# A change to a kernel

A Trainium2 kernel in raw Bass. Each change is traced through the code before it is run; then its result is given, and at the end why.

## The inputs

From the reference program:

~~~python
D_MODEL = 1024
BATCH = 1
SEQ = 512
DEPTH = 2
DEC_BATCH = 8
DEC_SEQ = 1
PAST_LEN = 1024
PAGE_SIZE = 128
HEAD_DIM = 64
ROT_DIM = HEAD_DIM // 4
ROPE_THETA = 500000.0
NSA_HEADS = 8
NSA_GROUPS = 2
NSA_HPG = NSA_HEADS // NSA_GROUPS
CMP_STRIDE = 16
CMP_BLOCK = 2 * CMP_STRIDE
SEL_BLOCK = 64
TOP_N = 16
WINDOW = 512
SB_HEADS = 4
FOX_HEADS = 4
FORGET_BIAS_INIT = 3.0
Q_BLOCK = 128
NSA_W = NSA_HEADS * HEAD_DIM
NSA_KV_W = NSA_GROUPS * HEAD_DIM
SB_W = SB_HEADS * HEAD_DIM
FOX_W = FOX_HEADS * HEAD_DIM
N_IN = NSA_W + 6 * NSA_KV_W + 3 * NSA_HEADS + 3 * SB_W + 3 * FOX_W + FOX_HEADS + 3 * D_MODEL
D_FF = ((8 * D_MODEL + 3 * 256 - 1) // (3 * 256)) * 256
SEL_FORCE_SCORE = 1.0e4
NEG_INF = -1.0e30
RMS_EPS = 1e-6
kernel_name = 'nsa_stickbreak_fox_hybrid_step'
~~~

The reference program's inputs, by name, type and shape:

~~~text
x_prompt: float32 [1, 512, 1024]
x_sample: float32 [8, 1, 1024]
cache_nsa_cmp_kv: float32 [2, 80, 128, 2, 2, 64]
cache_nsa_sel_kv: float32 [2, 80, 128, 2, 2, 64]
cache_sb_kv: float32 [2, 80, 128, 2, 4, 64]
cache_fox_kv: float32 [2, 80, 128, 2, 4, 64]
cache_fox_logf: float32 [2, 80, 128, 4]
state_nsa_win_kv: float32 [2, 8, 512, 2, 2, 64]
page_table: int32 [8, 8]
norm_mix_g: float32 [2, 1024]
norm_ffn_g: float32 [2, 1024]
norm_final_g: float32 [1024]
w_in: float32 [2, 1024, 5916]
b_forget: float32 [2, 4]
cmp_pos: float32 [2, 32, 64]
w_cmp_k: float32 [2, 2048, 64]
w_cmp_v: float32 [2, 2048, 64]
w_up_nsa: float32 [2, 512, 1024]
w_up_sb: float32 [2, 256, 1024]
w_up_fox: float32 [2, 256, 1024]
w_out: float32 [2, 1024, 1024]
w_ffn_gate: float32 [2, 1024, 2816]
w_ffn_up: float32 [2, 1024, 2816]
w_ffn_down: float32 [2, 2816, 1024]
~~~

## The kernel

This version passes the check below. Parts that the changes do not touch are left out, as marked.

~~~python
import concourse.bass as bass
from concourse import mybir
from contextlib import ExitStack
import numpy as np
P = 128
D = 1024
KD = D // P
SEQ, NS = 512, 8
T = SEQ + NS
H2 = T // 2
TT = SEQ // P
DEPTH = 2
PAST, PAGE = 1024, 128
NPG = PAST // PAGE
NPOOL = NS * NPG * 5 // 4
DH = 64
G = 2
STRIDE, CBLK = 16, 32
NCP = SEQ // STRIDE - 1
NCS = PAST // STRIDE - 1
NBLK = PAST // 64
WIN = 512
DFF = 2816
NF = DFF // P
N_IN = 5916
NEG = -1.0e30
EPS = 1e-6
SCALE = DH ** -0.5
CMPK, CMPV, SELK, SELV, WINK, WINV, SBQ, SBK, SBV, FXQ, FXK, FXV = 4, 5, 6, 7, 8, 9, 10, 12, 14, 16, 18, 20
NT = 22
QTILES = (0, 1, 2, 3, SBQ, SBQ + 1, FXQ, FXQ + 1)
ROPE = (0, 1, 2, 3, CMPK, SELK, WINK)
NAT = (CMPK, CMPV, SELK, SELV, WINK, WINV, SBK, SBK + 1, SBV, SBV + 1, FXK, FXK + 1, FXV, FXV + 1)
NATV = (SELV, WINV, SBV, SBV + 1, FXV, FXV + 1)
# ... lines 35 to 41 stand in the diff
    _c += _w
NCONST = _c
NKEEP = CONST["mcausal"][0]
CHUNKS = ([("in", c) for c in range(6)] + [("cmp", 0)]
          + [x for h in range(2) for x in [("up", h)] + [("mg", h, b) for b in range(3)]]
          + [("out", 0), ("out", 1)] + [("ffn", j) for j in range(NF // 2)]
          + [("down", n, h) for n in range(4) for h in range(2)])
RING = 3
NCH = len(CHUNKS)
assert NCH % RING == 0
UNITS = ([("cmp", b, h) for b in range(NS) for h in range(2)] + [("selk", b, 0) for b in range(NS)]
         + [("wink", b, 0) for b in range(NS)]
         + [(k, b, h) for b in range(NS) for h in range(2) for k in ("fxk", "sbk")]
         + [u for b in range(NS) for u in [("selv", b, 0)] + [(k, b, h) for h in range(2) for k in ("fxv", "sbv")] + [("winv", b, 0)]])
NU = len(UNITS)
USLOTS = 6
NKU = UNITS.index(("selv", 0, 0))
KSTEPS = {"cmp": 2, "selk": 2, "wink": 1, "fxk": 2, "sbk": 2}
UT = (4, 5, 6, 7, 8, 9, 12, 13)
ACT_CHAIN, DVE_CHAIN = 12, 85
PAIRS = [("nsa", t) for t in range(4)] + [("fox", 0), ("fox", 1)]
SOFT = [(p, br) for p in range(4) for br in ("cmp", "sel", "win")] + [(4, "fox"), (5, "fox")]
ITEMS = [(u, i) for u in range(len(SOFT)) for i in range(TT)]
TURNS = [(u, j) for u in UNITS[2 * NS:NKU] for j in range(KSTEPS[u[0]])]
# ... lines 66 to 73 left out
def in_order():
    dec = [("sc", 0), ("sc", 1), ("sc", 2)]
    last = {u[0]: n for n, (u, j) in enumerate(TURNS) if u[0][0] != "p"}
    done = {last["selk"]: 0, last["wink"]: 1}
    for n in range(len(TURNS) - 2):
        dec.append(("turn_s", n))
        if n:
# ... lines 81 to 83 left out
            if n - 3 in done:
                dec.append(("weigh_s", done[n - 3]))
    n = len(TURNS) - 2
    dec += [("score_s", n - 1), ("news", 2), ("soft", 2), ("zs", 0)]
    val = [("weigh_s", 2), ("zs", 1), ("turn_s", n), ("zs", 2), ("turn_s", n + 1), ("zs", 3)]
    val += [("value_s", u) for u in range(NKU, NU)]
# ... lines 90 to 115 left out
        self.more = more
def w_dmas(ch):
    return {"cmp": 2, "up": 4, "ffn": 2}.get(ch[0], {("in", 0): 8, ("in", 2): 2}.get(ch, 1))
def u_dmas(u):
    return {"cmp": 4, "selk": 8, "selv": 8, "wink": 1, "winv": 1}.get(u[0], 4)
def layer_counts():
    items = len(ITEMS)
    ksteps = CMPT + len(TURNS)
    c = dict(sq_ready=2 * KD, sq_used=2 * KD, rs_ready=2, h_ready=2 * KD, x_upd=2 * KD,
             proj_ps=NT, proj_ev=NT, rot_ps=len(ROPE), rope_done=len(ROPE), nat_ps=len(NAT), nat_ev=len(NAT),
             new_ps=1, new_ev=1, gate_ps=1, gate_ev=1, gate_sig=1, lf_abs=1, lf_ln=1, lf_done=1, cum_ps=1, cum_ev=1,
             sig_dma=32, lf_in=16 * NS * NPG, out_dma=16 * (2 * len(NAT) + 2), q_ev=1, new_ready=1,
             ck_ps=1, ck_ev=1, cvt_ps=1, cvt_ev=1,
             kt_ps=ksteps, kt_ev=ksteps, cs_ps=8, cs_ev=8, cvs_ps=2, cvs_ev=2, wv_in=32, cmp_zero=2,
             s_ps=items, nm_ready=items, exp_done=items, rr_ready=items, p_scaled=items, pt_ps=2 * items,
             pt_ev_a=items, pt_ev_d=items, pv_done=len(SOFT), o_ev=8,
             sbz_ps=4, sb_ln=4, sb_sp=4, sbc_ps=4, sb_w=4, sb_pv=4,
# ... lines 133 to 139 stand in the diff
    f32, bf16, i32 = mybir.dt.float32, mybir.dt.bfloat16, mybir.dt.int32
    ALU, ACT, AX = mybir.AluOpType, mybir.ActivationFunctionType, mybir.AxisListType
    PER = layer_counts()
    ctx = ExitStack()
    with ctx:
        def sb(name, shape, dt=f32):
            return ctx.enter_context(nc.sbuf_tensor(name, shape, dt))
        xT = sb("xT", [P, KD, T])
        hT = sb("hT", [P, KD, T])
        PT = sb("PT", [P, NT, T])
        ring = sb("ring", [P, RING, 4096])
        ARENA = 6500
        arena = sb("arena", [P, ARENA])
        units = sb("units", [P, USLOTS, 1024])
        vnat = sb("vnat", [P, len(NATV), TT, P])
        cst = sb("cst", [P, NKEEP])
        maskb = sb("maskb", [P, 4 * P], bf16)
# ... lines 157 to 176 left out
        LF = sb("LF", [P, NPG, NS, 4])
# ... lines 178 to 184 left out
        pgt = sb("pgt", [1, NS * NPG], i32)
# ... lines 186 to 189 left out
        ps = ctx.enter_context(nc.psum_tensor("ps", [P, 8, 512], f32))
        def ar(at, *shape):
            n = int(np.prod(shape))
            v = arena[:, at:at + n]
            if len(shape) == 1:
                return v
            names = "abcd"[:len(shape)]
            return v.rearrange(f"p ({' '.join(names)}) -> p {' '.join(names)}", **dict(zip(names, shape)))
        posn = ar(5120, DEPTH, G, DH)[0:CBLK]
        sq, rs, rinv = ar(0, 2, T), ar(2 * T, T), ar(3 * T, T)
        ropet, knat, natS = ar(0, T), ar(T, len(NATV) + 2, TT * P), ar(T + 7 * 512 + 512, len(NAT), P)
        KC = ar(0, 2, 2, PAST)
        cvT = ar(4096, 2, NCS)
        WC = [ring[:, 2 * j, :].rearrange("p (l e) -> p l e", l=CBLK) for j in range(2)]
        PTb = ring[:, 0, :].rearrange("p (a b c) -> p a b c", a=2, b=TT)
        Pb = ring[:, 2, 0:2048].rearrange("p (a b c) -> p a b c", a=2, b=2)
        zt, spb, wb = (ring[:, 0, i * 1280:(i + 1) * 1280] for i in range(3))
# ... lines 207 to 212 stand in the diff
        sg = [vnat[:, :, :, :].rearrange("p a b c -> p (a b c)")[:, i * T:(i + 1) * T] for i in range(2)]
        dg = ar(4372, 3, 64)[0:64]
        DM, pcT, t17 = ar(4564, 160)[0:NS], ar(4724, 64)[0:64], ar(4788, 4, 20)[0:64]
        UP = ar(0, 12, T)
        fs = ar(0, 2, T)
        def C(name, rows=P):
            a, n = CONST[name]
            return cst[0:rows, a:a + n]
        identb, mcausal, mstrict, mcmpb = (maskb[:, i * P:(i + 1) * P] for i in range(4))
        ident, rot = C("ident"), C("rot")
        o0 = CONST["upper"][0]
        cum_fwd = cst[:, o0:o0 + 4 * P]
        o1 = CONST["ones"][0]
        cum_bwd = cst[:, o1:o1 + 8 * P]
        sems = {}
        for name in list(PER) + ["const_in", "const_ok", "xt_ps", "xt_in", "y_ps", "y_ev", "y_dma", "win_dma", "pg_in",
                                 "post_ps", "dve_chain", "act_chain", "init_z"] \
                + [f"w{i}" for i in range(RING)] + [f"u{i}" for i in range(USLOTS)]:
            sems[name] = ctx.enter_context(nc.semaphore(name))
        CREDIT = {"down_ps": PER["down_ps"], "v_used": PER["v_used"]}
# ... lines 233 to 246 left out
        def at(eng, name, l, n):
            assert n >= 1, name
            return count(eng, l, PER[name], n + CREDIT.get(name, 0) + BASE.get(name, 0))
        def apart(eng):
            value = regs[eng.engine]["value"]
            eng.reg_add(value, value, 1)
            eng.reg_mul(value, value, 2)
# ... lines 254 to 268 left out
        for n, u in enumerate(UNITS):
# ... lines 270 to 274 left out
        for n, u in enumerate(UNITS):
            if n < 2 * NS:
                unit_read.append(("kt_ps", 8 * (n // 4) + 4 + n % 4 + 1))
            elif n < NKU:
                unit_read.append(("kt_ps", CMPT + TURN_OF[u, KSTEPS[u[0]] - 1] + 1))
            else:
                unit_read.append(("v_used", n - NKU + 1))
# ... lines 282 to 285 left out
        def unit_in(eng, l, u):
            n = UNITS.index(u)
# ... lines 288 to 295 left out
        def _(sp):
# ... lines 297 to 299 left out
            dma(ar(0, TT, D), A["x_prompt"][0].rearrange("(t p) d -> p t d", p=P)).then_inc(sems["const_in"], 16)
            dma(ar(TT * D, D)[0:NS], A["x_sample"].rearrange("b s d -> (b s) d")).then_inc(sems["const_in"], 16)
# ... lines 302 to 315 left out
            def load_chunk(l, n):
# ... lines 317 to 323 left out
                def put(at, k, cols, src):
                    dma(slot[:, at:at + k * cols].rearrange("p (k n) -> p k n", k=k), src).then_inc(sem, 16)
# ... lines 326 to 334 left out
                elif ch[0] == "in":
                    c0 = (0, 512, 1024, 1304, 1816, 2328)[ch[1]]
                    put(0, KD, 512, w_in[:, :, c0:c0 + 512])
                elif ch[0] == "cmp":
                    compression(l, "w_cmp_k", slot, sem)
                elif ch[0] == "mg":
                    c0 = 2844 + ch[2] * D + ch[1] * 512
                    put(0, KD, 512, w_in[:, :, c0:c0 + 512])
                elif ch[0] == "up":
                    cs = slice(ch[1] * 512, ch[1] * 512 + 512)
# ... lines 345 to 352 left out
                elif ch[0] == "out":
                    put(0, KD, 512, A["w_out"][l].rearrange("(k p) n -> p k n", p=P)[:, :, ch[1] * 512:ch[1] * 512 + 512])
                elif ch[0] == "ffn":
                    for j, w in enumerate(("w_ffn_gate", "w_ffn_up")):
                        put(j * 2048, KD, 256, A[w][l].rearrange("(k p) n -> p k n", p=P)[:, :, ch[1] * 256:ch[1] * 256 + 256])
                else:
                    put(0, NF // 2, 256, A["w_ffn_down"][l].rearrange("(h k p) n -> h p k n", h=2, p=P)[ch[2]][:, :, ch[1] * 256:ch[1] * 256 + 256])
            page_regs = [sp.alloc_register(f"pages{i}") for i in range(NS * NPG // 2)]
            page_reg = sp.alloc_register("page")
            held = set()
            def load_unit(l, n):
                kind, b, h = UNITS[n]
# ... lines 365 to 370 left out
                def pages_known(first, n):
                    for k in range(first // 2, (first + n) // 2):
                        if k not in held:
                            held.add(k)
# ... lines 375 to 378 left out
                def rows(name):
# ... lines 380 to 384 left out
                if kind == "selk":
                    pages_known(b * NPG, NPG)
                    first = page(b * NPG)
                    if b == 0:
                        sp.wait_ge(sems["new_ready"], at(sp, "new_ready", Layer(0), 1))
                    for i in range(b * NPG, (b + 1) * NPG):
                        pg = page(i) if i > b * NPG else first
                        dma(LFP[i:i + 1, :], rows("cache_fox_logf")[bass.ds(l * NPOOL + pg, 1)]).then_inc(sems["lf_in"], 16)
                if kind in ("wink", "winv"):
                    c0 = 0 if kind == "wink" else P
# ... lines 395 to 397 left out
                else:
                    name, c0, cols = {"cmp": ("cache_nsa_cmp_kv", 0, 256), "selk": ("cache_nsa_sel_kv", 0, 128),
                                      "selv": ("cache_nsa_sel_kv", 128, 128), "fxk": ("cache_fox_kv", 0, 256),
                                      "fxv": ("cache_fox_kv", 256, 256), "sbk": ("cache_sb_kv", 0, 256),
                                      "sbv": ("cache_sb_kv", 256, 256)}[kind]
                    k = 1024 // cols
                    pages_known(b * NPG + h * k, k)
                    first = page(b * NPG + h * k)
                    free()
                    for j in range(k):
                        pg = page(b * NPG + h * k + j) if j else first
                        dma(slot[:, j * cols:(j + 1) * cols], rows(name)[l * NPOOL + pg][:, c0:c0 + cols]).then_inc(sem, 16)
            with sp.Fori(0, DEPTH) as l:
# ... lines 411 to 421 left out
                for n in range(USLOTS, NU):
# ... lines 423 to 427 left out
        def _(pe):
            mm = nc.tensor.matmul
            def tp(o, i, n):
                return nc.tensor.transpose(o, i, ident[0:n, 0:n])
            pe.sem_inc(sems["down_ps"], PER["down_ps"])
            pe.sem_inc(sems["v_used"], PER["v_used"])
            pe.wait_ge(sems["const_in"], 16 * 12)
            for k in range(KD):
                if k >= 2:
                    pe.wait_ge(sems["x_upd"], k - 1)
                for t in range(TT):
                    tp(ps[:, 2 * (k % 2), t * P:(t + 1) * P], ar(0, TT, D)[:, t, k * P:(k + 1) * P], P)
                tp(ps[:, 2 * (k % 2) + 1, 0:NS], ar(TT * D, D)[0:NS, k * P:(k + 1) * P], NS).then_inc(sems["xt_ps"], 1)
# ... lines 441 to 443 left out
            def norm(l, w):
                pe.wait_ge(sems["x_upd"], count(pe, l, PER["x_upd"], w * KD + KD - 2))
                for k in range(KD):
                    pe.wait_ge(sems["sq_ready"], at(pe, "sq_ready", l, w * KD + k + 1))
                    mm(ps[:, 0, 0:H2], C("ones")[:, 0:P], sq[:, k % 2, 0:H2], start=k == 0, stop=k == KD - 1)
                    mm(ps[:, 1, 0:H2], C("ones")[:, 0:P], sq[:, k % 2, H2:T], start=k == 0, stop=k == KD - 1).then_inc(sems["sq_used"], 1)
            def tile(b, pairs):
                n = len(pairs)
                for k, (w, a) in enumerate(pairs):
                    mm(ps[:, b, 0:H2], w, a[:, 0:H2], start=k == 0, stop=k == n - 1)
                    last = mm(ps[:, b + 1, 0:H2], w, a[:, H2:T], start=k == 0, stop=k == n - 1)
                return last
            def project(l):
                def post(i):
                    pe.wait_ge(sems["proj_ev"], at(pe, "proj_ev", l, i + 1))
                    if i in ROPE:
# ... lines 460 to 465 left out
                        mm(ps[:, 5, 0:H2], rot, PT[:, i, H2:T], start=True, stop=True).then_inc(sems["rot_ps"], 1)
# ... lines 467 to 477 left out
                for i in range(NT):
# ... lines 479 to 483 left out
                    for k in range(KD):
# ... lines 485 to 487 left out
                        last = mm(ps[:, 2 * (i % 2) + 1, 0:H2], w[:, k, j * P:(j + 1) * P], hT[:, k, H2:T], start=k == 0, stop=k == KD - 1)
                    last.then_inc(sems["proj_ps"], 1)
                    if i == WINV:
# ... lines 491 to 494 left out
                        for k in range(KD):
                            last = mm(ps[0:NS, 4, 264:292], hT[:, k, SEQ:T], w[:, k, 256:284], start=k == 0, stop=k == KD - 1)
# ... lines 497 to 504 left out
                for n, i in enumerate(NAT):
                    last = tp(ps[0:NS, n // 4, n % 4 * P:(n % 4 + 1) * P], PT[:, i, SEQ:T], P)
                last.then_inc(sems["new_ps"], 1)
            def cumulate(l):
                pe.wait_ge(sems["lf_done"], at(pe, "lf_done", l, 1))
                for t in range(TT):
                    last = mm(ps[0:4, 4, t * P:SEQ], lfn[:, t, :], cum_fwd[:, 0:SEQ - t * P], start=t == 0, stop=True, skip_group_check=True)
                last.then_inc(sems["cum_ps"], 1)
            def compress(l):
# ... lines 514 to 550 left out
                for q in range(4):
# ... lines 552 to 560 left out
                    apart(pe)
# ... lines 562 to 566 left out
            def heads(idx):
                kind, t = PAIRS[idx]
                return t if kind == "nsa" else FXQ + t
            def scores(l, n):
# ... lines 571 to 575 left out
                for hh in range(2):
                    r = slice(hh * DH, (hh + 1) * DH)
                    o = ps[:, hh, :]
                    q = PT[r, qt, i * P:(i + 1) * P]
                    if br == "cmp":
                        mm(o[:, 0:NCP], q, ckP[r, 0, 0:NCP], start=True, stop=True, skip_group_check=True)
                        last = mm(o[:, 0:NCP], identb, mcmpb[:, i * 32:i * 32 + NCP], start=False, stop=True, skip_group_check=True)
                        continue
                    kt = {"sel": SELK, "win": WINK}.get(br) or FXK + idx - 4
                    w = (i + 1) * P
                    mm(o[:, 0:w], q, PT[r, kt, 0:w], start=True, stop=True, skip_group_check=True)
                    if br == "fox":
                        h = 2 * (idx - 4) + hh
                        mm(o[:, 0:w], C("onehot", 4)[:, h * P:(h + 1) * P], ncum[:, 0:w], start=False, stop=True, skip_group_check=True)
                    last = mm(o[:, i * P:w], identb, mcausal, start=False, stop=True, skip_group_check=True)
# ... lines 591 to 605 left out
            def values(l, u):
# ... lines 607 to 612 left out
                for hh in range(2):
                    r = slice(hh * DH, (hh + 1) * DH)
                    o = ps[r, 3, :]
                    if br == "cmp":
                        last = mm(o, cvP[0:NCP, r], PTb[0:NCP, hh, 0, :], start=True, stop=True, skip_group_check=True)
                        continue
                    v = {"sel": 0, "win": 1}.get(br)
                    v = idx if v is None else v
                    for j in range(TT):
                        last = mm(o[:, j * P:SEQ], vnat[:, v, j, r], PTb[:, hh, j, j * P:SEQ], start=br == "fox" and j == 0,
                                  stop=True, skip_group_check=True)
# ... lines 624 to 626 left out
            def stick(l, hd):
                f, hh = hd // 2, hd % 2
                r = slice(hh * DH, (hh + 1) * DH)
# ... lines 630 to 634 left out
                for j in (0, 1, 3, 2):
                    w = SEQ - j * P
                    mm(zp[:, ZO[j]:ZO[j] + w], PT[r, SBK + f, j * P:(j + 1) * P], PT[r, SBQ + f, j * P:SEQ], start=j != 3, stop=True, skip_group_check=True)
                    last = mm(zp[:, ZO[j]:ZO[j] + P], identb, mstrict, start=False, stop=True, skip_group_check=True)
                last.then_inc(sems["sbz_ps"], 1)
            def behind(l, hd):
                pe.wait_ge(sems["sb_sp"], at(pe, "sb_sp", l, hd + 1))
                for j in range(TT):
                    w = SEQ - j * P
                    last = mm(zp[:, ZO[j]:ZO[j] + w], C("nupper"), spb[:, ZO[j]:ZO[j] + w], start=False, stop=True, skip_group_check=True)
                    for i in range(j + 1, TT):
                        w = SEQ - i * P
                        o = ZO[j] + (i - j) * P
                        last = mm(zp[:, o:o + w], C("nones"), spb[:, ZO[i]:ZO[i] + w], start=False, stop=True, skip_group_check=True)
                last.then_inc(sems["sbc_ps"], 1)
            def stick_v(l, hd):
                f, hh = hd // 2, hd % 2
                r = slice(hh * DH, (hh + 1) * DH)
# ... lines 653 to 655 left out
                for j in range(TT):
                    w = SEQ - j * P
                    last = mm(ps[r, 3, j * P:SEQ], vnat[:, 2 + f, j, r], wb[:, ZO[j]:ZO[j] + w], start=j == 0, stop=True, skip_group_check=True)
                last.then_inc(sems["sb_pv"], 1)
            def sc(l, part):
                if part == 0:
# ... lines 662 to 664 left out
                elif part == 1:
                    pe.wait_ge(sems["sc_p"], at(pe, "sc_p", l, 1))
                    apart(pe)
                    mm(ps[0:64, 5, 128:128 + 64], C("group", 64), pc[:, :], start=True, stop=True).then_inc(sems["pg_ps"], 1)
            def turn_s(l, n):
# ... lines 670 to 680 left out
                bank = ps[:, 4, :]
                if u[0][0] == "p" or u[0] == "lf":
                    apart(pe)
                if u[0] == "lf":
                    for h in range(4):
                        last = tp(bank[:, h * 64:(h + 1) * 64], LFP[:, h:512:4], 64)
                elif u[0] == "p_cmp":
                    last = tp(ps[0:NCS, 4, 0:64], pc[:, 0:NCS], 64)
                elif u[0] == "p_sel":
                    for i in range(NPG):
                        last = tp(bank[:, i * 64:(i + 1) * 64], SS[0:64, i * P:(i + 1) * P], 64)
                elif u[0] == "p_win":
                    for i in range(4):
                        last = tp(bank[:, i * 64:(i + 1) * 64], SW[0:64, i * P:(i + 1) * P], 64)
                elif u[0] == "p_fox":
                    for i in range(NPG):
                        last = tp(bank[:, i * 32:(i + 1) * 32], SF[0:32, i * P:(i + 1) * P], 32)
                elif u[0] == "p_new":
                    mm(ps[0:NS, 4, 0:64], C("row8", 64), dg[:, 0, :], start=True, stop=True)
                    mm(ps[0:NS, 4, 64:128], C("row8", 64), dg[:, 1, :], start=True, stop=True)
                    last = mm(ps[0:NS, 4, 128:160], C("row4", 32), dg[0:32, 2, 0:32], start=True, stop=True)
                else:
                    v = s.rearrange("p (j c) -> p j c", c={"selk": 128, "wink": 128}.get(u[0], 256))
                    for i in range(4):
                        if u[0] in ("selk", "wink"):
                            last = tp(bank[:, i * P:(i + 1) * P], v[:, 4 * j + i, :], P)
                        else:
                            last = tp(bank[:, i * P:(i + 1) * P], v[:, i, j * P:(j + 1) * P], P)
                last.then_inc(sems["kt_ps"], 1)
            def score_s(l, n):
# ... lines 711 to 713 left out
                kind, b, h = u
                pe.wait_ge(sems["kt_ev"], at(pe, "kt_ev", l, CMPT + n + 1))
                kt = KT[:, SCORE_OF[n] % 2, :]
                if kind == "selk":
                    last = mm(ps[0:64, 6 + j, :], qn[:, b, :], kt, start=b == 0, stop=b == NS - 1)
                elif kind == "wink":
# ... lines 720 to 722 left out
                else:
                    if b == 0 and h == 0 and j == 0 and kind == "fxk":
                        pe.wait_ge(sems["s_ev"], at(pe, "s_ev", l, 2))
                    q, r = (qf, slice(0, 32)) if kind == "fxk" else (qs, slice(32, 64))
                    last = mm(ps[r, 6 + h, :], q[:, j, b, :], kt, start=b == 0 and j == 0, stop=True, skip_group_check=True)
                last.then_inc(sems["smm"], 1)
            def news(l, c):
# ... lines 730 to 733 left out
                if c == 2:
                    for j in range(NPG):
                        for h in range(2):
                            w = min((j + 1) * P - h * 512, 512)
                            if w > 0:
                                a = (7 - j) * P + h * 512
                                mm(ps[0:32, 6 + h, 0:w], LF[:, j, :, :].rearrange("p b h -> p (b h)"), cum_bwd[:, a:a + w],
                                   start=False, stop=True, skip_group_check=True)
# ... lines 742 to 749 left out
            def zs(l, part):
                if part == 1:
                    pe.wait_ge(sems["s_ev"], at(pe, "s_ev", l, 4))
                    apart(pe)
                    for j in range(NPG):
                        last = nc.tensor.transpose(ps[:, 7, j * 32:(j + 1) * 32], ZS[:, j * P:(j + 1) * P], ident[64:96, 64:96])
                    last.then_inc(sems["zt_ps"], 1)
                elif part == 2:
                    pe.wait_ge(sems["z_sp"], at(pe, "z_sp", l, 1))
                    mm(ps[:, 5, 0:256], C("nupper"), zsp[:, :], start=True, stop=True, skip_group_check=True)
                    for k in range(1, NPG):
                        last = mm(ps[:, 5, 0:(NPG - k) * 32], C("nones"), zsp[:, k * 32:256], start=False, stop=True, skip_group_check=True)
                    last.then_inc(sems["zc_ps"], 1)
            def value_s(l, n):
                kind, b, h = UNITS[n]
                sk = dict(stop=True, skip_group_check=True)
                if n == NKU:
                    pe.wait_ge(sems["kt_ev"], at(pe, "kt_ev", l, CMPT + len(TURNS)))
                    pe.wait_ge(sems["z_w"], at(pe, "z_w", l, 1))
                    mm(ps[:, 6, 0:64], vnew[:, 0, :], DM[:, 0:64], start=True, **sk)
                    mm(ps[:, 6, 0:64], vnew[:, 1, :], DM[:, 64:128], start=False, **sk)
                    for c in range(NS):
                        mm(ps[:, 6, c * 8:(c + 1) * 8], cvS[:, c, :], pcT[0:NCS, c * 8:(c + 1) * 8], start=False, **sk)
                    for f in range(2):
# ... lines 774 to 791 stand in the diff
                pe.wait_ge(sems["cvt_ev"], at(pe, "cvt_ev", l, 1))
                pe.wait_ge(sems["cvs_ev"], at(pe, "cvs_ev", l, 2))
                pe.wait_ge(sems["q_ev"], at(pe, "q_ev", l, 1))
                for part in PLAN:
# ... lines 796 to 801 stand in the diff
                pe.wait_ge(sems["o_ev"], at(pe, "o_ev", l, 8))
                n = 0
                for hf in range(2):
                    w = weights_in(pe, l, ("up", hf))
                    for br in range(3):
                        k0 = (0, 4, 6)[br]
                        for c in range(4):
                            if n >= 4:
                                pe.wait_ge(sems["mt_ev"], at(pe, "mt_ev", l, n - 3))
                            tile(2 * (n % 4), [(w[:, (k0 + k) * 512 + c * P:(k0 + k) * 512 + (c + 1) * P], PT[:, t, :]) for k, t in enumerate(OT[br])]
                                 ).then_inc(sems["mt_ps"], 1)
                            n += 1
                    for br in range(3):
                        w = weights_in(pe, l, ("mg", hf, br)).rearrange("p (k n) -> p k n", k=KD)
                        for c in range(4):
                            pe.wait_ge(sems["mt_ev"], at(pe, "mt_ev", l, n - 3))
                            tile(2 * (n % 4), [(w[:, k, c * P:(c + 1) * P], hT[:, k, :]) for k in range(KD)]).then_inc(sems["mt_ps"], 1)
                            n += 1
# ... lines 820 to 830 left out
            def ffn(l):
                for i in range(NF):
                    w = weights_in(pe, l, ("ffn", i // 2)).rearrange("p (j k n) -> p j k n", j=2, k=KD)
                    c = slice((i % 2) * P, (i % 2 + 1) * P)
# ... lines 835 to 864 left out
            for k in range(KD):
# ... lines 866 to 870 left out
                tp(ps[0:NS, 5 + 2 * (k % 2), 0:P], hT[:, k, SEQ:T], P).then_inc(sems["y_ps"], 1)
        @block.scalar
        def _(act):
# ... lines 874 to 884 left out
            def project(l):
                rows = lambda a: a.rearrange("p (t c) -> p t c", t=TT)
# ... lines 887 to 889 left out
                def store(n):
                    t = NAT[n]
                    act.wait_ge(sems["nat_ev"], at(act, "nat_ev", l, n + 1))
                    src = vnat[:, NATV.index(t), :, :] if t in NATV else rows(knat[:, NATK.index(t), :])
# ... lines 894 to 986 left out
            def sc(l, part):
                if part == 0:
                    act.wait_ge(sems["sc_nm"], at(act, "sc_nm", l, 1))
                    fn(pc[:, 0:NCS], ps[0:64, 5, 64:64 + NCS], ACT.Exp, bias=s1[:, 0:1], accum_out=s1[:, 1:2]).then_inc(sems["sc_exp"], 1)
            def soft(l, i):
                S, rows = ((SS, 64), (SW, 64), (SF, 32))[i]
                act.wait_ge(sems["s_nm"], at(act, "s_nm", l, i + 1))
                fn(S[0:rows], S[0:rows], ACT.Exp, bias=s1[0:rows, 4 + 4 * i:5 + 4 * i], accum_out=s1[0:rows, 5 + 4 * i:6 + 4 * i]).then_inc(sems["s_exp"], 1)
            def zs(l, part):
                if part == 1:
# ... lines 997 to 1000 left out
                elif part == 3:
                    act.wait_ge(sems["z_sum"], at(act, "z_sum", l, 1))
                    fn(zw[:, :, :].rearrange("p j c -> p (j c)"), za, ACT.Exp).then_inc(sems["z_w"], 1)
            def attend(l):
                for part in PLAN:
                    {"scores": scores, "turn": turn, "values": values, "stick": stick, "behind": behind, "stick_v": stick_v,
                     "sc": sc, "soft": soft, "zs": zs}.get(part[0], lambda *_: None)(l, *part[1:])
# ... lines 1008 to 1044 left out
        def _(pool):
            with pool.Fori(0, DEPTH) as i0:
                l = in_layers(pool, i0)
                for j, c in enumerate((3, 5)):
                    pool.wait_ge(sems[chunk_read[c][0]], at(pool, chunk_read[c][0], l, chunk_read[c][1]))
                    apart(pool)
                    nc.gpsimd.memset(WC[j][0:DH, :, DH:P], 0.0)
                    nc.gpsimd.memset(WC[j][DH:P, :, 0:DH], 0.0).then_inc(sems["cmp_zero"], 1)
                for n, (u, i) in enumerate(ITEMS):
# ... lines 1054 to 1057 left out
                    apart(pool)
                    for hh in range(2):
                        p, one = Pb[:, b, hh, 0:w], rr[:, b, hh:hh + 1]
                        if br == "fox":
                            last = nc.gpsimd.tensor_scalar(p, p, one, None, ALU.mult)
                        else:
                            c = (idx + 4 * hh) * 3 + ("cmp", "sel", "win").index(br)
                            last = nc.gpsimd.tensor_scalar(p, p, one, gnat[:, i, c:c + 1], ALU.mult, ALU.mult)
                    last.then_inc(sems["p_scaled"], 1)
        @block.vector
        def _(dve):
# ... lines 1069 to 1074 left out
            def own(ins, name, l, n):
                ins.then_inc(sems[name], 1)
                dve.wait_ge(sems[name], at(dve, name, l, n))
            dve.wait_ge(sems["const_in"], 16 * 12)
            v.memset(epsb[:, :], EPS)
            v.tensor_copy(identb, ident)
# ... lines 1081 to 1086 left out
            for k in range(KD):
                dve.wait_ge(sems["xt_ps"], k + 1)
                v.tensor_copy(xT[:, k, 0:SEQ], ps[:, 2 * (k % 2), :])
                v.tensor_copy(xT[:, k, SEQ:T], ps[:, 2 * (k % 2) + 1, 0:NS]).then_inc(sems["x_upd"], 1)
# ... lines 1091 to 1093 left out
            def norm(l, w, g):
# ... lines 1095 to 1098 left out
                for k in range(KD):
                    v.scalar_tensor_tensor(hT[:, k, :], xT[:, k, :], g(k), rinv, ALU.mult, ALU.mult).then_inc(sems["h_ready"], 1)
            def project(l):
                def rope(i):
# ... lines 1103 to 1105 left out
                    v.tensor_tensor(half(ropet), pair(4), half(C("sin")), ALU.mult)
                    link(v.tensor_tensor(PT[:, i, :], PT[:, i, :], C("cos"), ALU.mult))
                    v.tensor_tensor(PT[:, i, :], PT[:, i, :], ropet, ALU.add).then_inc(sems["rope_done"], 1)
# ... lines 1109 to 1113 left out
                for i in range(NT + 2):
                    if i == WINK:
# ... lines 1116 to 1119 left out
                        v.tensor_tensor(lfn[:, :, :], gnat[:, :, 24:28], b.rearrange("p (a h) -> p a h", a=1).broadcast_to([P, TT, 4]), ALU.add)
                        v.tensor_tensor(lfs[:, :], gsmp[:, 24:28], b[0:NS, :], ALU.add).then_inc(sems["gate_ev"], 1)
# ... lines 1122 to 1137 left out
                for g in range(G):
                    r = slice(g * DH, (g + 1) * DH)
                    dst = qn[r, :, :].rearrange("p b c -> p (b c)")
                    for t in range(4):
                        v.tensor_copy(dst[:, g * 4 + t:g * 4 + t + 72 * 7 + 1:72], PT[r, t, SEQ:T])
                    for f in range(2):
                        c = 2 * f + g
                        v.tensor_copy(qs[r, f, :, :].rearrange("p b c -> p (b c)")[:, c:c + 36 * 7 + 1:36], PT[r, SBQ + f, SEQ:T])
                        last = v.tensor_copy(qf[r, f, :, :].rearrange("p b c -> p (b c)")[:, c:c + 36 * 7 + 1:36], PT[r, FXQ + f, SEQ:T])
                last.then_inc(sems["q_ev"], 1)
                dve.wait_ge(sems["cum_ps"], at(dve, "cum_ps", l, 1))
                v.tensor_scalar(ncum[:, :], ps[0:4, 4, :], -1.0, None, ALU.mult).then_inc(sems["cum_ev"], 1)
            def compress(l):
                dve.wait_ge(sems["ck_ps"], at(dve, "ck_ps", l, 1))
                link(v.tensor_copy(cbias[:, :], ps[:, 2:4, 64]))
                for j in range(2):
                    last = v.tensor_scalar(ckP[:, j, 0:NCP], ps[:, 2 + j, 0:NCP], cbias[:, j:j + 1], None, ALU.add)
# ... lines 1155 to 1163 left out
                def compressed(q, kv):
                    dve.wait_ge(sems["cs_ps"], at(dve, "cs_ps", l, 2 * q + kv + 1))
                    to = cvT[:, :, :] if kv else ckT[:, 2 * q:2 * q + 2, :]
                    v.tensor_scalar(to.rearrange("p b n -> p (b n)"), ps[:, 4 + kv, 0:2 * NCS], cbias[:, kv:kv + 1], None, ALU.add
# ... lines 1168 to 1185 left out
            def weigh(l, n):
# ... lines 1187 to 1189 left out
                if SOFT[u][1] == "cmp":
                    m = CONST["cmp01"][0] + i * 32
                    link(v.tensor_tensor(Pb[:, b, :, 0:NCP], Pb[:, b, :, 0:NCP],
                                         cst[:, m:m + NCP].rearrange("p (a c) -> p a c", a=1).broadcast_to([P, 2, NCP]), ALU.mult))
# ... lines 1194 to 1209 left out
            def stick(l, hd):
# ... lines 1211 to 1213 left out
                v.scalar_tensor_tensor(spb, zp, 0.0, zt, ALU.max, ALU.add).then_inc(sems["sb_sp"], 1)
            nb = NBLK
            def sc(l, part):
                if part == 0:
                    dve.wait_ge(sems["sc_ps"], at(dve, "sc_ps", l, 1))
                    v.tensor_reduce(s1[:, 0:1], ps[0:64, 5, 64:64 + NCS], AX.X, ALU.max, negate=True).then_inc(sems["sc_nm"], 1)
                elif part == 1:
# ... lines 1221 to 1223 left out
                    v.tensor_scalar(pc[:, 0:NCS], pc[:, 0:NCS], s1[:, 2:3], None, ALU.mult).then_inc(sems["sc_p"], 1)
                else:
                    dve.wait_ge(sems["pg_ps"], at(dve, "pg_ps", l, 1))
                    link(v.tensor_copy(pgb[:, 1:65], ps[0:64, 5, 128:192]))
                    link(v.tensor_tensor(dg[:, 0, :], pgb[:, 0:64], pgb[:, 1:65], ALU.add))
# ... lines 1229 to 1232 left out
                    link(v.tensor_tensor(t17[:, 1, 1:nb - 1], t17[:, 1, 1:nb - 1], C("blk", 64), ALU.mult))
                    link(v.tensor_reduce(s1[:, 3:4], t17[:, 1, 1:nb - 1], AX.X, ALU.max))
                    link(v.memset(t17[:, 2, 0:nb], 0.0))
                    link(v.tensor_scalar(t17[:, 2, 1:nb - 1], C("blk", 64), s1[:, 3:4], NEG, ALU.is_equal, ALU.mult))
                    own(v.tensor_scalar(pc[:, 0:NCS], pc[:, 0:NCS], g64[:, 0:1], None, ALU.mult), "drop", l, 1)
            def turn_s(l, n):
                u, j = TURNS[n]
                dve.wait_ge(sems["kt_ps"], at(dve, "kt_ps", l, CMPT + n + 1))
                bank = ps[:, 4, :]
                if u[0] == "lf":
                    for hh in range(4):
                        last = v.tensor_copy(LF[:, :, :, hh], bank[:, hh * 64:(hh + 1) * 64].rearrange("p (b j) -> p j b", b=NS))
# ... lines 1245 to 1247 left out
                elif u[0] == "p_sel":
                    v.tensor_copy(PTs[:, :, :].rearrange("p j c -> p (j c)"), bank).then_inc(sems["kt_ev"], 1)
                elif u[0] == "p_win":
                    v.tensor_copy(PTw[:, :, :].rearrange("p j c -> p (j c)"), bank[:, 0:256]).then_inc(sems["kt_ev"], 1)
                elif u[0] == "p_fox":
                    v.tensor_copy(PTf[:, :, :].rearrange("p j c -> p (j c)"), bank[:, 0:256]).then_inc(sems["kt_ev"], 1)
                elif u[0] == "p_new":
                    v.tensor_copy(DM[:, :], ps[0:NS, 4, 0:160]).then_inc(sems["kt_ev"], 1)
                else:
# ... lines 1257 to 1259 left out
                    v.tensor_copy(KT[:, m % 2, :], bank).then_inc(sems["kt_ev"], 1)
            SOFTS = ((SS, 64, 1024), (SW, 64, 512), (SF, 32, 1024))
            def soft(l, i):
                S, rows, n = SOFTS[i]
                dve.wait_ge(sems["snew"], at(dve, "snew", l, i + 1))
                v.tensor_copy(S[0:rows, n:n + 1], ps[0:rows, 5, i:i + 1])
                if i == 0:
                    own(v.tensor_tensor(SS[0:64, 0:1024].rearrange("p (b c) -> p b c", c=64),
                                        ps[0:64, 6:8, :].rearrange("p a (b c) -> p (a b) c", c=64),
                                        t17[:, 2, 0:nb].rearrange("p (b a) -> p b a", a=1).broadcast_to([64, nb, 64]), ALU.add), "s_ev", l, 1)
                elif i == 1:
                    own(v.tensor_copy(SW[0:64, 0:512], ps[0:64, 6, :]), "s_ev", l, 2)
                else:
                    own(v.tensor_scalar(SF[0:32, 0:1024], ps[0:32, 6:8, :].rearrange("p a c -> p (a c)"), l32[:, 0:1], None, ALU.add), "s_ev", l, 3)
                c = 4 + 4 * i
                v.tensor_reduce(s1[0:rows, c:c + 1], S[0:rows], AX.X, ALU.max, negate=True).then_inc(sems["s_nm"], 1)
            def weigh_s(l, i):
                S, rows, n = SOFTS[i]
                c = 4 + 4 * i
                dve.wait_ge(sems["s_exp"], at(dve, "s_exp", l, i + 1))
                link(v.reciprocal(s1[0:rows, c + 2:c + 3], s1[0:rows, c + 1:c + 2]))
                if i < 2:
                    link(v.tensor_tensor(s1[0:rows, c + 2:c + 3], s1[0:rows, c + 2:c + 3], g64[:, i + 1:i + 2], ALU.mult))
                own(v.tensor_scalar(S[0:rows], S[0:rows], s1[0:rows, c + 2:c + 3], None, ALU.mult), "s_p", l, i + 1)
                v.tensor_scalar(dg[0:rows, i, 0:rows], ident[0:rows, 0:rows], S[0:rows, n:n + 1], None, ALU.mult).then_inc(sems["dg"], 1)
            def zs(l, part):
                if part == 0:
                    v.tensor_copy(ZS, ps[32:64, 6:8, :].rearrange("p a c -> p (a c)")).then_inc(sems["s_ev"], 1)
                elif part == 2:
                    dve.wait_ge(sems["z_abs"], at(dve, "z_abs", l, 1))
                    own(v.scalar_tensor_tensor(zsp, ps[:, 7, 0:256], 0.0, za, ALU.max, ALU.add), "z_sp", l, 1)
                elif part == 3:
# ... lines 1292 to 1303 stand in the diff
                        v.tensor_copy(PT[r, t, SEQ:T], ps[r, 6, g * 4 + t:g * 4 + t + 57:8])
                    for f in range(2):
                        v.tensor_copy(PT[r, FXQ + f, SEQ:T], ps[r, 6, 64 + f * 16 + g:64 + f * 16 + g + 15:2])
                        last = v.tensor_copy(PT[r, SBQ + f, SEQ:T], ps[r, 6, 96 + f * 16 + g:96 + f * 16 + g + 15:2])
                last.then_inc(sems["so_ev"], 1)
            def merge(l):
                for k in range(24):
                    hf, br, c = k // 12, k % 12 // 4, k % 4
                    dve.wait_ge(sems["mt_ev"], at(dve, "mt_ev", l, 24 * hf + 12 + k % 12 + 1))
                    u = PT[:, UT[4 * hf + c], :]
                    if br == 0:
                        v.tensor_tensor(u, sg[k % 2], UP[:, 4 * br + c, :], ALU.mult).then_inc(sems["mul"], 1)
                        continue
                    own(v.tensor_tensor(UP[:, 4 * br + c, :], sg[k % 2], UP[:, 4 * br + c, :], ALU.mult), "mul", l, k + 1)
                    if br == 1:
                        link(v.tensor_tensor(u, u, UP[:, 4 * br + c, :], ALU.add))
                    else:
                        v.tensor_tensor(u, u, UP[:, 4 * br + c, :], ALU.add).then_inc(sems["u_ready"], 1)
                for n in range(8):
                    dve.wait_ge(sems["mt_ps"], at(dve, "mt_ps", l, 48 + n + 1))
                    v.tensor_tensor(half(xT[:, n, :]), half(xT[:, n, :]), pair(2 * (n % 4)), ALU.add).then_inc(sems["x_upd"], 1)
            def ffn(l):
                for i in range(NF):
                    dve.wait_ge(sems["ffn_s"], at(dve, "ffn_s", l, i + 1))
                    dve.wait_ge(sems["ffn_u"], at(dve, "ffn_u", l, i + 1))
                    v.tensor_tensor(half(PT[:, i, :]), half(fs[:, i % 2, :]), pair(4 + 2 * (i % 2)), ALU.mult).then_inc(sems["hid"], 1)
                for n in range(4):
                    dve.wait_ge(sems["down_ps"], at(dve, "down_ps", l, 2 * n + 2))
                    for c in range(2):
                        v.tensor_tensor(half(xT[:, 2 * n + c, :]), half(xT[:, 2 * n + c, :]), pair(4 * (n % 2) + 2 * c), ALU.add).then_inc(sems["x_upd"], 1)
# ... lines 1334 to 1355 left out
def constants():
    t = np.zeros((P, NCONST), np.float32)
    def put(name, a):
        c, n = CONST[name]
        t[0:a.shape[0], c:c + n] = a.reshape(a.shape[0], n)
    i, j = np.arange(P)[:, None], np.arange(P)[None, :]
    put("ident", np.eye(P))
    rot = np.zeros((P, P))
    for h in range(P // DH):
        for d in range(8):
            rot[h * DH + d + 8, h * DH + d] = -1.0
            rot[h * DH + d, h * DH + d + 8] = 1.0
    put("rot", rot)
    put("upper", (i <= j).astype(np.float32))
    put("ones", np.ones((P, 7 * P)))
    put("later", (i > j).astype(np.float32))
    put("nupper", -(i >= j).astype(np.float32))
    put("nones", -np.ones((P, P)))
    inv = (np.float32(500000.0) ** (-np.arange(8, dtype=np.float32) / np.float32(8))).astype(np.float32)
    pos = np.concatenate([np.arange(SEQ), np.full(NS, PAST)]).astype(np.float32)
    ang = (pos[None, :] * inv[:, None]).astype(np.float32)
    cos, sin = np.ones((P, T), np.float32), np.zeros((P, T), np.float32)
    for h in range(P // DH):
        for o in (0, 8):
            cos[h * DH + o:h * DH + o + 8], sin[h * DH + o:h * DH + o + 8] = np.cos(ang), np.sin(ang)
    put("cos", cos)
    put("sin", sin)
    r, c = np.arange(64)[:, None], np.arange(64)[None, :]
# ... lines 1384 to 1389 stand in the diff
    sees = (np.arange(32)[None, None, :] * STRIDE + CBLK - 1 <= tok) & (np.arange(32) < NCP)
    put("cmp01", sees.astype(np.float32))
    put("mcausal", np.where(j > i, NEG, 0.0))
    put("mstrict", np.where(i >= j, NEG, 0.0))
    put("mcmp", np.where(sees, 0.0, NEG))
    return t
_INS = ["x_prompt", "x_sample", "cache_nsa_cmp_kv", "cache_nsa_sel_kv", "cache_sb_kv", "cache_fox_kv", "cache_fox_logf",
        "state_nsa_win_kv", "page_table", "norm_mix_g", "norm_ffn_g", "norm_final_g", "w_in", "b_forget", "cmp_pos",
        "w_cmp_k", "w_cmp_v", "w_up_nsa", "w_up_sb", "w_up_fox", "w_out", "w_ffn_gate", "w_ffn_up", "w_ffn_down"]
_OUTS = [("y_prompt", (1, SEQ, D)), ("y_sample", (NS, 1, D)),
         ("p_cmp", (DEPTH, 1, SEQ, 2, G, DH)), ("p_sel", (DEPTH, 1, SEQ, 2, G, DH)), ("p_sb", (DEPTH, 1, SEQ, 2, 4, DH)),
         ("p_fox", (DEPTH, 1, SEQ, 2, 4, DH)), ("p_logf", (DEPTH, 1, SEQ, 4)), ("p_win", (DEPTH, 1, WIN, 2, G, DH)),
         ("s_cmp", (DEPTH, NS, 1, 2, G, DH)), ("s_sel", (DEPTH, NS, 1, 2, G, DH)), ("s_sb", (DEPTH, NS, 1, 2, 4, DH)),
         ("s_fox", (DEPTH, NS, 1, 2, 4, DH)), ("s_logf", (DEPTH, NS, 1, 4)), ("s_win", (DEPTH, NS, WIN, 2, G, DH))]
def kernel(**inputs):
    import concourse.bacc as bacc
    from concourse.bass_utils import run_bass_kernel_spmd
    nc = bacc.Bacc("TRN2", target_bir_lowering=False, num_devices=1, dynamic_dma_scratch_size=1024)
    arrays = {f"in_{n}": np.ascontiguousarray(inputs[n]) for n in _INS}
    arrays["in_consts"] = constants()
    args = {n[3:]: nc.dram_tensor(n, a.shape, mybir.dt.from_np(a.dtype), kind="ExternalInput").ap() for n, a in arrays.items()}
    outs = {n: nc.dram_tensor(f"out_{n}", s, mybir.dt.float32, kind="ExternalOutput").ap() for n, s in _OUTS}
    build(nc, args, outs)
    r = run_bass_kernel_spmd(nc, [arrays], core_ids=[0])
    return tuple(r.results[0][f"out_{n}"] for n, _ in _OUTS)
~~~

## The check

Each version is built for the chip and then run in the instruction-level simulator with its race detector on. The run must end, and the outputs must be finite and agree with the reference within bounds. A version can fail by a data race, a semaphore race, a deadlock, NaN or inf, wrong values, a read of memory that it has not written, or a refusal by the build. The simulator fills memory that was never written with NaN and refuses most reads of bytes that still belong to an earlier tile.

## Change 1, to the kernel above

~~~diff
--- before.py
+++ after.py
@@ -35,7 +35,7 @@
 NATK = tuple(t for t in NAT if t not in NATV)
 CONST, _c = {}, 0
 for _n, _w in (("ident", P), ("rot", P), ("upper", P), ("ones", 7 * P), ("later", P), ("nupper", P),
-               ("nones", P), ("cos", T), ("sin", T), ("group", 64), ("row8", 8), ("row4", 8),
+               ("nones", P), ("cos", T), ("sin", T), ("group", 64), ("row8", 8), ("row4", 8), ("mine", 8),
                ("blk", NBLK - 2), ("onehot", 4 * P), ("cmp01", TT * 32),
                ("mcausal", P), ("mstrict", P), ("mcmp", TT * 32)):
     CONST[_n] = (_c, _w)
@@ -133,7 +133,7 @@
              smm=sum(KSTEPS[u[0]] for u in UNITS[:NKU] if u[0] in ("selk", "wink", "fxk", "sbk")),
              sc_ps=1, sc_nm=1, sc_exp=1, sc_p=1, pg_ps=1, drop=1, snew=3, s_ev=4, s_nm=3, s_exp=3, s_p=3,
              zt_ps=1, z_abs=1, z_sp=1, zc_ps=1, z_w=1, z_sum=1, dg=3,
-             v_used=NU - NKU, so_ev=1,
+             v_used=NU - NKU, acc_up=NS, so_ps=1, so_ev=1,
              mt_ps=56, mt_ev=48, mul=24, u_ready=8, ffn_g=NF, ffn_s=NF, ffn_u=NF, hid=NF, down_ps=8)
     return c
 def build(nc, A, out):
@@ -207,6 +207,7 @@
         SS, PTs, SW, PTw = ar(0, 1025), ar(1028, NPG, 64), ar(1544, 513), ar(2060, 4, 64)
         SF, PTf = ar(2320, 1025), ar(3348, NPG, 32)
         za, zsp, zw = ar(3604, 256), ar(3860, 256), ar(4116, NPG, 32)
+        acc = ar(0, 256)
         ZS = arena[64:96, 0:1024]
         LFP = ar(4880, 512)[0:NS * NPG]
         KT = ar(5396, 2, 512)
@@ -774,18 +775,19 @@
                         mm(ps[:, 6, 64 + f * 16:64 + (f + 1) * 16], vnew[:, 4 + f, :],
                            DM[:, 128:160].rearrange("a (b h) -> a b h", h=4)[:, :, 2 * f:2 * f + 2], start=False, **sk)
                 s = unit_in(pe, l, UNITS[n])
+                bank = ps[:, 4 + 3 * (b % 2), :]
+                if kind == "selv" and b >= 2:
+                    pe.wait_ge(sems["acc_up"], at(pe, "acc_up", l, b - 1))
                 if kind in ("selv", "winv"):
                     s = s.rearrange("p (j c) -> p j c", j=8)
-                    for j in range(8 if kind == "selv" else 4):
-                        p = PTs if kind == "selv" else PTw
-                        last = mm(ps[:, 6, b * 8:(b + 1) * 8], s[:, j, :], p[:, j, b * 8:(b + 1) * 8], start=False, **sk)
+                    p, n_t = (PTs, NPG) if kind == "selv" else (PTw, 4)
+                    for j in range(n_t):
+                        last = mm(bank[0:64, 0:P], p[:, j, :], s[:, j, :], start=kind == "selv" and j == 0, **sk)
                 else:
                     s = s.rearrange("p (j c) -> p j c", j=4)
-                    p, o = (PTf, 64) if kind == "fxv" else (zw, 96)
+                    p, rows = (PTf, slice(64, 96)) if kind == "fxv" else (zw, slice(96, 128))
                     for j in range(4):
-                        for f in range(2):
-                            last = mm(ps[:, 6, o + f * 16 + b * 2:o + f * 16 + b * 2 + 2], s[:, j, f * P:(f + 1) * P],
-                                      p[:, 4 * h + j, b * 4 + 2 * f:b * 4 + 2 * f + 2], start=False, **sk)
+                        last = mm(bank[rows, 0:256], p[:, 4 * h + j, :], s[:, j, :], start=h == 0 and j == 0, **sk)
                 last.then_inc(sems["v_used"], 1)
             def attend(l):
                 pe.wait_ge(sems["cum_ev"], at(pe, "cum_ev", l, 1))
@@ -796,6 +798,15 @@
                     {"scores": scores, "turn": turn, "values": values, "stick": stick, "behind": behind, "stick_v": stick_v,
                      "sc": sc, "turn_s": turn_s, "score_s": score_s, "news": news, "zs": zs, "value_s": value_s}.get(
                         part[0], lambda *_: None)(l, *part[1:])
+                pe.wait_ge(sems["acc_up"], at(pe, "acc_up", l, NS))
+                apart(pe)
+                sk = dict(start=False, stop=True, skip_group_check=True)
+                mm(ps[:, 6, 0:64], acc[:, 0:P], ident[:, 0:64], **sk)
+                for p, o in ((64, 64), (96, 96)):
+                    one = ident[:, p:p + 32].rearrange("a (b h) -> a b h", h=4)
+                    for f in range(2):
+                        last = mm(ps[:, 6, o + f * 16:o + (f + 1) * 16], acc[:, f * P:(f + 1) * P], one[:, :, 2 * f:2 * f + 2], **sk)
+                last.then_inc(sems["so_ps"], 1)
             OT = [[0, 1, 2, 3], [SBQ, SBQ + 1], [FXQ, FXQ + 1]]
             def merge(l):
                 pe.wait_ge(sems["so_ev"], at(pe, "so_ev", l, 1))
@@ -1292,12 +1303,26 @@
                     dve.wait_ge(sems["zc_ps"], at(dve, "zc_ps", l, 1))
                     link(v.tensor_copy(za, ps[:, 5, 0:256]))
                     v.tensor_tensor(za, za, ps[:, 7, 0:256], ALU.add).then_inc(sems["z_sum"], 1)
+            def value_s(l, n):
+                kind, b, h = UNITS[n]
+                if kind != "winv":
+                    return
+                dve.wait_ge(sems["v_used"], at(dve, "v_used", l, n - NKU + 1))
+                if b == 0:
+                    v.memset(acc[0:64, P:256], 0.0)
+                for rows, w in ((slice(0, 64), P), (slice(64, 128), 256)):
+                    o, mine = ps[rows, 4 + 3 * (b % 2), 0:w], C("mine")[rows, b:b + 1]
+                    if b == 0:
+                        last = v.tensor_scalar(acc[rows, 0:w], o, mine, None, ALU.mult)
+                    else:
+                        last = v.scalar_tensor_tensor(acc[rows, 0:w], o, mine, acc[rows, 0:w], ALU.mult, ALU.add)
+                own(last, "acc_up", l, b + 1)
             def attend(l):
                 dve.wait_ge(sems["sig_dma"], at(dve, "sig_dma", l, 32))
                 for part in PLAN:
                     {"scores": scores, "weigh": weigh, "turn": turn, "stick": stick, "sc": sc, "turn_s": turn_s, "soft": soft,
-                     "weigh_s": weigh_s, "zs": zs}.get(part[0], lambda *_: None)(l, *part[1:])
-                dve.wait_ge(sems["v_used"], at(dve, "v_used", l, NU - NKU))
+                     "weigh_s": weigh_s, "zs": zs, "value_s": value_s}.get(part[0], lambda *_: None)(l, *part[1:])
+                dve.wait_ge(sems["so_ps"], at(dve, "so_ps", l, 1))
                 for g in range(G):
                     r = slice(g * DH, (g + 1) * DH)
                     for t in range(4):
@@ -1384,6 +1409,8 @@
     put("group", (r // 4 == c // 4).astype(np.float32))
     put("row8", (r // 8 == np.arange(8)[None, :]).astype(np.float32))
     put("row4", (np.arange(32)[:, None] // 4 == np.arange(8)[None, :]).astype(np.float32))
+    q = np.arange(P)[:, None]
+    put("mine", (np.where(q < 64, q // 8, q % 32 // 4) == np.arange(8)[None, :]).astype(np.float32))
     put("blk", np.tile(np.arange(1, NBLK - 1), (64, 1)).astype(np.float32))
     put("onehot", np.repeat(np.eye(4), P, axis=1))
     tok = np.arange(TT)[None, :, None] * P + np.arange(P)[:, None, None]
~~~

### Trace

1. Hunks in order.
- `CONST` gains `("mine", 8)` before `blk`, so `NKEEP` and `cst` grow by 8 columns.
- `layer_counts` gains `acc_up=NS` (8) and `so_ps=1`.
- `acc = ar(0, 256)`: arena columns 0..255, all 128 partitions.
- PE `value_s`: operands swapped, output to `bank = ps[:, 4 + 3 * (b % 2), :]`, plus a wait on `acc_up`.
- PE `attend` tail: wait `acc_up` 8, five matmuls into bank 6, increment `so_ps`.
- DVE: new `value_s`, and its tail wait changes from `v_used` to `so_ps`.
- `constants()` writes `mine`.

2. Constants. `put("mine", ...)` is a [128, 8] array and fits its 8 columns. It precedes `mcausal`, so it lies inside `cst`, and DVE waits `const_in` 16*12 at start. For q<64 the value is q//8 == b; for q = 64..127 it is q%32//4 == b. Row 63 gives 7, row 68 gives 1, row 127 gives 7. The growth is 32 bytes per partition. Several tiles are in unprinted lines, so no total can be formed.

3. Shapes in PE `value_s`. selv: lhsT `p[:, j, :]` is [128, 64], rhs `s[:, j, :]` is [128, 128], and the output `bank[0:64, 0:P]` is [64, 128]. fxv: lhsT [128, 32], rhs [128, 256], output `bank[64:96, 0:256]`. sbv is the same at `bank[96:128]`. All fit one 2 KiB bank. Is an output starting at partition 96 legal? The Trainium skill's TensorE page gives the column tile as the output's start partition, at 0/32/64/96. M=32 starting at 96 stays inside that quadrant. The builder's own check is not printed.

4. Accumulate bits. Order for one b is selv, fxv0, sbv0, fxv1, sbv1, winv. selv j=0 has `start=True` and clears quadrants 0 and 1; fxv h=0, j=0 clears quadrant 2; sbv h=0, j=0 clears quadrant 3. Could one start wipe another's sum? The skill's PSUM page measures the clear as bank × written quadrants, so these three do not meet. winv has `start=False` and adds to selv in rows 0..63, as intended.

5. First use of banks 4 and 7. Bank 4 was the turn bank; its last reader is DVE's `p_new` copy into `DM`, which raises `kt_ev`. PE at `n == NKU` waits `kt_ev` at `CMPT + len(TURNS)`. Bank 7 was the `zs` bank; DVE reads `ps[:, 7, 0:256]` for `z_sum`, ACT waits `z_sum` before raising `z_w`, and PE waits `z_w` at NKU. The b=0 and b=1 units are therefore closed without `acc_up`. The printed prefill parts use banks 0, 1 and 3; `zp` and `turn` definitions are left out, though bank 6 and 7 score sums already coexist with them.

6. Ping-pong. b=2 (bank 4) waits `acc_up` 1, raised by DVE after winv b=0. b=3 (bank 7) waits 2, raised after b=1. b=7 waits 6, after b=5. Only selv waits, but fxv, sbv and winv follow it on PE, and PE's matmuls run in program order. DVE reads a bank only after that b's winv `v_used`. So no PE write meets a DVE read in one bank.

7. Deadlock? Both engines walk PLAN. DVE at winv b waits for PE at the same part; PE up to there needs `acc_up` only from winv b-2, already behind DVE. `UNITS` ends with winv 7, so the largest wait is `NU - NKU`, the value formerly awaited. `acc_up` gets 8 increments a layer, `so_ps` one, matching PER. DVE uses `own`, not `link`, so `DVE_CHAIN` is untouched. The SP loader's free on `v_used` keeps its counts, one increment per unit.

8. Is `acc` free when written? Columns 0..255 carry `SS` on partitions 0..63 and `ZS` on 64..95. `SS` was read last by PE's `p_sel` transposes, whose `kt_ev` precedes NKU on PE. `ZS` was read by PE's `zt` transposes, before `z_w`. ACT's Exp on `SS` was awaited by `weigh_s` through `s_exp`. `PTs` starts at 1028, `PTf` at 3348, `zw` at 4116: none overlaps. DVE's first write follows `v_used` of winv 0, after all of these. `UP = ar(0, 12, T)` is reused in merge, which PE enters only after `so_ev`, itself after `so_ps`.

9. DVE operands. `tensor_scalar` takes PSUM rows 0..63 or 64..127 with a pointer scalar from the same partitions. `scalar_tensor_tensor` has one PSUM and one SBUF tensor input, within the limit of one PSUM input. At b=0 columns 0..127 (rows 0..63) and 0..255 (rows 64..127) are initialised by multiplication; `v.memset(acc[0:64, P:256], 0.0)` fills the rest. Each later b reads `acc` written at the previous b; `own` waits on the last of the two instructions and DVE is strict FIFO, so the stale same-engine read is closed. The pair inside one b is on disjoint partitions.

10. Is every PSUM value read written? Rows 0..63 columns 0..127 by selv; rows 64..127 columns 0..255 by fxv and sbv. Wrong-batch rows are finite products, multiplied by 0.

11. Final fold. `acc[:, 0:P]` as lhsT against `ident[:, 0:64]` gives out[d, c] = acc[c, d]; column b*8+k equals the former one. Fox: `one[:, :, 2f:2f+2]` picks rows 64 + 4b + 2f + i, placed at 64 + f*16 + 2b + i, the former column. sb uses 96 likewise. Are bits right in bank 6? The first NKU matmul has `start=True` with M=128, clearing all four quadrants; columns 0..63 and fox columns add to the new-token terms, and sb columns overwrite if clear. The split of the d half, `acc[:, f * P:(f + 1) * P]`, matches the former `s[:, j, f * P:(f + 1) * P]`.

12. Reading the result. DVE waits `so_ps`, attached to the last of these matmuls, then copies bank 6. PE does nothing in bank 6 until merge, which waits `so_ev`.

13. Weighing. No ordering, value or initialisation fault was found. The riskiest new access is PE's refill of bank 4 at b=2 against DVE's read, closed by `pe.wait_ge(sems["acc_up"], at(pe, "acc_up", l, b - 1))`. The residual risk is a builder refusal of the partition-96 output or an unprinted use of banks 4 and 7. A pass is the expected result.

Verdict before the run: it passes the check (chance of passing: 80 in 100).

### Result

The version passed the check.

## Why change 1 passed

A near version failed with a data race:

~~~text
PsumBankConflict: PSUM bank conflict (core 0): PE WRITE(ps) and the earlier PE WRITE(ps) both use PSUM bank 6, partitions 0-31, and nothing orders them: the earlier instruction is PE instruction #2483 and engine PE is only synchronized with PE instructions through #2480. PSUM collision: two Tensor Engine matmuls from different row tiles (stationary operands at SBUF partitions 64 and 96, tiling mode 32x128) write the same PSUM bank quadrant (partitions 0-127 and 0-127) without ordering. The PE array runs different row tiles of one tiling mode concurrently; on trn2 this is NRT error 1004 (PSUM_COLLISION) at 4 or more fp32 columns per matmul and silently wrong sums at 1-2 columns.
[cut]
~~~

From that version to this one:

~~~diff
--- before.py
+++ after.py
@@ -802,9 +802,9 @@
                 apart(pe)
                 sk = dict(start=False, stop=True, skip_group_check=True)
-                mm(ps[:, 6, 0:64], acc[0:64, 0:P], ident[0:64, 0:64], **sk)
+                mm(ps[:, 6, 0:64], acc[:, 0:P], ident[:, 0:64], **sk)
                 for p, o in ((64, 64), (96, 96)):
-                    one = ident[p:p + 32, p:p + 32].rearrange("a (b h) -> a b h", h=4)
+                    one = ident[:, p:p + 32].rearrange("a (b h) -> a b h", h=4)
                     for f in range(2):
-                        last = mm(ps[:, 6, o + f * 16:o + (f + 1) * 16], acc[p:p + 32, f * P:(f + 1) * P], one[:, :, 2 * f:2 * f + 2], **sk)
+                        last = mm(ps[:, 6, o + f * 16:o + (f + 1) * 16], acc[:, f * P:(f + 1) * P], one[:, :, 2 * f:2 * f + 2], **sk)
                 last.then_inc(sems["so_ps"], 1)
             OT = [[0, 1, 2, 3], [SBQ, SBQ + 1], [FXQ, FXQ + 1]]
@@ -1309,4 +1309,6 @@
                     return
                 dve.wait_ge(sems["v_used"], at(dve, "v_used", l, n - NKU + 1))
+                if b == 0:
+                    v.memset(acc[0:64, P:256], 0.0)
                 for rows, w in ((slice(0, 64), P), (slice(64, 128), 256)):
                     o, mine = ps[rows, 4 + 3 * (b % 2), 0:w], C("mine")[rows, b:b + 1]
~~~

The place most easily broken is the final fold of `acc` into bank 6. It issues five matmuls with no wait between them, all writing `ps[:, 6, ...]` on all 128 output partitions. In the near version their stationary operands were slices: `acc[0:64, 0:P]`, then `acc[p:p + 32, ...]` with p = 64 and p = 96. The message names two row tiles, "stationary operands at SBUF partitions 64 and 96, tiling mode 32x128", writing the same bank quadrant unordered. The pair is likely one matmul of the p=64 loop trip and one of the p=96 trip.

The rule is in the message and in the Trainium skill's PSUM page: different row tiles may not write one bank × quadrant at the same time. In the passing version `acc[:, f * P:(f + 1) * P]` and `acc[:, 0:P]` span all 128 rows, so there is only one row tile. Selection moves to `ident[:, p:p + 32]`, whose other rows are zero.

The full contraction now also reads rows 0 to 63 of columns 128 to 255, which no `tensor_scalar` writes. `v.memset(acc[0:64, P:256], 0.0)` makes them zero; without it they would by the printed code still hold the finite weights left there by `SS`, which the zero rows of `ident` cancel; only NaN or inf there could spoil the sums (not run).

On a chip. No chip run of this version is shown, and a pass in the simulator leaves that open.

The trace in hindsight. The forecast came without the row-tile question: step 11 checked the fold's columns and accumulate bits, and step 12 its reader, but neither asked whether the five unordered matmuls share a row tile, where the near version failed. Step 9 did close the companion risk with the `memset`. Step 13 named bank 4's refill as the riskiest access; the near version broke in bank 6 instead.

Step 5 rested on the tail of `TURNS` and on `zp` and `turn`, which are left out; step 2 left the space sum open. The result settles that the build takes the output at partition 96 and the extra columns, and that the checker finds no conflict in banks 4 and 7.

To carry over. When matmuls with no wait between them write one PSUM bank × quadrant, compare the start and length of their stationary operands' partitions; if a slice is widened to all 128 rows to make one row tile, check that every newly read row was written.
